# A change to a kernel

A Trainium2 kernel in raw Bass. Each change is traced through the code before it is run; then its result is given, and at the end why.

## The inputs

From the reference program:

~~~python
D_MODEL = 1024
BATCH = 1
SEQ = 128
DEPTH = 2
DEC_BATCH = 1
DEC_SEQ = 128
PAST_LEN = 128
GRID_W = 64
EPS = 1e-6
MIN_GATE = 1e-30
ROPE_BASE = 10000.0
Q_BLOCK = 128
H_DA = 8
DA_QK = 32
DA_V = 64
H_RET = 4
RET_DK = 64
RET_DV = 64
RET_CHUNK = 64
H_HG = 4
HG_DK = 64
HG_DV = 64
HG_CHUNK = 16
D_DA_QK = H_DA * 2 * DA_QK
D_DA_V = H_DA * DA_V
D_RET_QK = H_RET * RET_DK
D_RET_V = H_RET * RET_DV
D_HG_K = H_HG * HG_DK
D_HG_V = H_HG * HG_DV
IN_SPLITS = (D_DA_QK, D_DA_QK, D_DA_V,
             D_RET_QK, D_RET_QK, D_RET_V, D_RET_V,
             D_HG_K, D_HG_K, D_HG_K, D_HG_V, D_HG_V)
D_IN = 2 * D_DA_QK + D_DA_V + 2 * D_RET_QK + 2 * D_RET_V + 3 * D_HG_K + 2 * D_HG_V
D_MIX = D_DA_V + D_RET_V + D_HG_V
N_EXPERTS = 16
N_GROUPS = 4
EXPERTS_PER_GROUP = 4
TOP_K = 2
D_EXPERT = 512
MASKED_SCORE = -2.0
kernel_name = "hybrid_diffusion_prefix_step"
~~~

The reference program's inputs, by name, type and shape:

~~~text
x_prompt: float32 [1, 128, 1024]
x_sample: float32 [1, 128, 1024]
cache_k: float32 [1, 2, 128, 8, 2, 32]
cache_v: float32 [1, 2, 128, 8, 64]
state_ret: float32 [1, 2, 2, 4, 64, 64]
state_hgrn: float32 [1, 2, 2, 4, 64, 64]
c: float32 [1, 1024]
c_ctx: float32 [1024]
w_in: float32 [2, 1024, 3840]
w_out: float32 [2, 1024, 1024]
w_ada: float32 [2, 1024, 6144]
b_ada: float32 [2, 6144]
norm_mix: float32 [2, 1024]
norm_ffn: float32 [2, 1024]
da_qnorm: float32 [2, 32]
da_knorm: float32 [2, 32]
da_lambda: float32 [2, 4, 32]
da_subln: float32 [2, 64]
ret_decay: float32 [2, 2, 4]
ret_norm: float32 [2, 64]
hg_lb: float32 [2, 256]
hg_norm: float32 [2, 64]
w_router: float32 [1024, 16]
router_bias: float32 [16]
w_gate: float32 [2, 16, 1024, 512]
w_up: float32 [2, 16, 1024, 512]
w_down: float32 [2, 16, 512, 1024]
~~~

## The kernel

This version passes the check below. Parts that the changes do not touch are left out, as marked.

~~~python
import itertools
import math
from contextlib import ExitStack
import numpy as np
import concourse.bass as bass
from concourse import mybir
from concourse.alu_op_type import AluOpType as ALU
P = 128
D = 1024
KC = D // P
L = 2
NG = 2
# ... lines 13 to 15 left out
NE, DE = 16, 512
KE = DE // P
SLOTS = 64
# ... lines 19 to 21 left out
RING = 8
KH = KC // 2
BLK = 512
FAR = 1024.0
# ... lines 26 to 32 left out
GRID_W = 64
def host_constants():
# ... lines 35 to 50 left out
    at = [(32 * (2 * a + h), g) for h in range(2) for a in range(2) for g in range(NG)]
    c["pickm"] = np.stack([t == row + g for row, g in at], 1)
    at = [(32 * j, g) for j in range(4) for g in range(NG)]
    c["pickg"] = np.stack([(t == row + g) | (t == row + NG) for row, g in at], 1)
    rows = P // GRID_W
    inv = 10000.0 ** (-np.arange(DQ // 4) / (DQ // 4))
    ang = np.concatenate([np.repeat(np.arange(rows), GRID_W)[:, None] * inv, np.tile(np.arange(GRID_W), rows)[:, None] * inv], -1)
# ... lines 58 to 63 stand in the diff
    li = [0.8 - 0.6 * math.exp(-0.3 * l) for l in range(L)]
    c["lami"] = np.tile(np.array([[a, 1.0 - a] for a in li]).reshape(1, -1), (P, 1))
    return {k: np.ascontiguousarray(v, dtype=np.float32) for k, v in c.items()}
class Ledger:
# ... lines 68 to 70 left out
        self.count, self.found, self.where, self.turn = {}, {}, "start", 0
    def made(self, sem, label=None, n=1):
        key = (sem, self.where)
        self.count[key] = self.count.get(key, 0) + n
        if label is not None:
            self.found[(self.place(), *label)] = (sem, self.where, self.count[key])
        return self.where, self.count[key]
    def place(self):
        return (self.where, self.turn) if self.where[0] == "T" else self.where
    def value(self, sem, where, n, cum, turn):
# ... lines 81 to 85 left out
        if where[0] in "TA":
            v += t(f"L{l}")
        if t("T0"):
            rounds = turn if where[0] == "T" else cum[l + (where[0] == "A")]
            v = rounds * t("T0") + v
        return v
TURNS = NE // 2
SECTIONS = [f"{w}{l}" for l in range(L) for w in "LTA"] + ["end"]
class Counts:
    def __init__(self, led, sem):
        self.led, self.sem, self.l, self.t = led, sem, 0, 0
        self.cum = {0: 0}
        self.last = None
    def value(self, sem, where, n):
        return self.led.value(sem, where, n, self.cum, self.t)
    def find(self, label, l=None):
# ... lines 102 to 107 left out
    def before(self, sem, l=None):
        return self.value(sem, f"L{self.l if l is None else l}", 0)
    def of(self, *label, l=None):
        return self.sem(self.find(label, l)[0])
    def at(self, *label, l=None):
        return self.value(*self.find(label, l))
    def makes(self, *label):
        self.last = (label[0], *self.led.made(label[0], label))
        return self.sem(label[0])
    def last_value(self):
        return self.value(*self.last)
    def claim(self, b):
        where, n = self.led.made(f"bank{b}_claim")
        t = self.led.totals
        for w in SECTIONS:
            t[(f"bank{b}_free", w)] = t.get((f"bank{b}_full", w), 0)
        return self.value(f"bank{b}_free", where, n - 1)
    def fills(self, b, *label):
        self.led.made(f"bank{b}_full", label)
        return self.sem(f"bank{b}_full")
    def freed(self, read, *label):
        sem, where, n = self.find(read)
        sem = sem.replace("_full", "_free")
        if label:
            self.led.found[((where, self.led.turn) if where[0] == "T" else where, *label)] = (sem, where, n)
        self.last = (sem, where, n)
        return self.sem(sem)
    def bank(self, *read):
        return int(self.find(read)[0][4])
    def loads(self, s):
        where, n = self.led.made(f"slot{s}_turn")
# ... lines 139 to 142 left out
def build(nc, io, known, final=False):
# ... lines 144 to 146 left out
    led = Ledger(known)
    led.final = final
    ap = io["ap"]
    v = nc.vector
    with ExitStack() as ctx:
        sems = {}
        def S(name):
            if name not in sems:
                sems[name] = ctx.enter_context(nc.semaphore(name))
            return sems[name]
        def sb(name, *shape):
            return ctx.enter_context(nc.sbuf_tensor(name, [P, *shape], f32))
        ps = ctx.enter_context(nc.psum_tensor("ps", [P, 8, BLK], f32))
        ring = sb("ring", RING, KH, BLK)
        x = sb("x", NG, D)
        proj = sb("proj", NG, N_TOK)
        xs = sb("xs", NG, D)
        hnT = sb("hnT", KC, NG * P)
        modX, modG = sb("modX", BLK), sb("modG", L, BLK)
        modTs = sb("modT", L, 4, KC, NG)
        C = {}
# ... lines 168 to 174 left out
        mods = sb("mods", L * 7 * KC)
# ... lines 176 to 190 left out
        wrt, rbias = C["wrt"].rearrange("p (k e) -> p k e", k=KC), C["rbias"]
        lam, lams = sb("lam", 8), sb("lams", 2)
        decT, decin, decend = sb("decT", HR, P), sb("decin", 2, HR // 2, P), sb("decend", HR, 2)
        stat = sb("stat", NG, 64)
        sq, t1, nsq = sb("sq", D), sb("t1", D), sb("nsq", BLK)
# ... lines 196 to 198 left out
        A = sb("A", NG, HR, P)
        e2 = sb("e2", 2, BLK)
# ... lines 201 to 209 left out
        gt, seatno = sb("gt", NG, NE), sb("seatno", NG, NE)
        need = sb("need", 8)
        roundsf = sb("roundsf", L + 1)
        roundsi = ctx.enter_context(nc.sbuf_tensor("roundsi", [P, L + 1], mybir.dt.int32))
        rt = sb("rt", 14, NG, NE)
# ... lines 215 to 217 left out
        xT = pf[:, 4 * BLK:6 * BLK].rearrange("p (k s) -> p k s", k=KC)
        ys = pf[:, 6 * BLK:8 * BLK].rearrange("p (h n) -> p h n", h=2)
        seat, seatG, seatT = (pf[:, 4 * D + i * NG * P:4 * D + (i + 1) * NG * P].rearrange("p (g s) -> p g s", g=NG) for i in range(3))
        rows = xs[:].rearrange("p g (k q) -> p g k q", k=KC)
        gbuf1 = xy[:].rearrange("p a h t -> p a (h t)")
# ... lines 223 to 228 stand in the diff
        def half_blocks(a, lv, z):
            return a.rearrange("p h (n z b) -> p h n z b", z=2, b=1 << lv)[:, :, :, z]
        def block_products(lv):
# ... lines 232 to 252 left out
        def one(i):
            return slice(i, i + 1)
# ... lines 255 to 258 left out
        def _(sp):
# ... lines 260 to 262 left out
            for s in range(RING):
                sp.sem_inc(c.makes(f"slot{s}_used"), 1)
# ... lines 265 to 314 left out
        def _(pe):
            c = Counts(led, S)
            led.where = "start"
            n_slots, n_tr, owed = [0], [0], []
            def mm(*a, **k):
                ins = nc.tensor.matmul(*a, **k)
                return ins
            def pay(ins):
                if owed:
                    ins.then_inc(S(f"slot{owed.pop(0)}_used"), 1)
                return ins
            def slot():
                s = n_slots[0] % RING
                n_slots[0] += 1
                pe.wait_ge(S(f"slot{s}_loaded"), c.loads(s))
                return s
            def sweep(out, lhs, rhs, n, free_group=False):
                for k in range(n):
                    last = mm(out, lhs(k), rhs(k), start=(k == 0), stop=(k == n - 1), skip_group_check=free_group)
                    if k < n - 1:
                        pay(last)
                return last
            def step_pattern(i, d):
                return C["tri"][:, (2 * i + d) * P:(2 * i + d + 1) * P]
            def bank_of_transposes(label, sources, b=None):
                if b is None:
                    b = (0, 3)[n_tr[0] % 2]
                    n_tr[0] += 1
                pe.wait_ge(S(f"bank{b}_free"), c.claim(b))
                for i, src in enumerate(sources):
                    last = nc.tensor.transpose(ps[:, b, i * P:(i + 1) * P], src, C["ident"][:])
                    if i < len(sources) - 1:
                        pay(last)
                last.then_inc(c.fills(b, *label), 1)
            def by_feature(stage, rows):
                transposed(stage, rows)
                copied(stage)
            def transposed(stage, rows):
                for g in range(NG):
                    pe.wait_ge(c.of(rows, g), c.at(rows, g))
# ... lines 355 to 364 stand in the diff
            ada_done = [0, 0]
            def ada_step(l, what, k):
                b = 1
                if k == 0:
                    pe.wait_ge(S(f"bank{b}_free"), c.claim(b))
# ... lines 370 to 376 left out
                if k == KC - 1:
                    last.then_inc(c.fills(b, "ada", l, what), 1)
# ... lines 379 to 383 left out
            for l in range(L):
                c.l = l
                led.where = f"L{l}"
                def modulation_by_feature(l, norm, b=0):
                    pe.wait_ge(c.of("modX", l, norm), c.at("modX", l, norm))
                    pe.wait_ge(S(f"bank{b}_free"), c.claim(b))
                    mv = modX[:].rearrange("p (q k) -> p k q", k=KC)
                    for k in range(KC):
                        for h in range(2):
                            last = mm(ps[64 * h:64 * h + 64, b, 4 * k:4 * k + 4], mv[:, k, :], C["pickm"][:, 4 * h:4 * h + 4], start=True, stop=True)
                            if k < KC - 1:
                                pay(last)
                    last.then_inc(c.fills(b, "modT", l, norm), 1)
                if l == 0:
# ... lines 398 to 414 stand in the diff
                    pe.wait_ge(S(f"bank{b}_free"), c.claim(b))
                    return b
                def by_head(name, p, ss):
                    b = next_bank()
                    for hl in range(2):
                        h = 2 * p + hl
                        for k in range(KC):
                            for d in range(2):
                                col = 64 * h + (256 * d if name == "f" else 0)
                                last = mm(ps[64 * d:64 * d + 64, b, 256 * hl:256 * (hl + 1)], ring[:, ss[k // KH], k % KH, col:col + 64], hnT[:, k, :], start=(k == 0), stop=(k == KC - 1), skip_group_check=True)
                                if not (hl and k == KC - 1 and d):
                                    pay(last)
# ... lines 427 to 432 stand in the diff
                        for k in range(KC):
                            col = 256 * a + P * hp
                            last = mm(ps[:, b, 256 * hp:256 * (hp + 1)], ring[:, ss[k // KH], k % KH, col:col + P], hnT[:, k, :], start=(k == 0), stop=(k == KC - 1))
                            if not (hp and k == KC - 1):
                                pay(last)
                    last.then_inc(c.fills(b, "projP", "r", a), 1)
                    if a:
                        owed.extend(ss)
                def by_token(name, g, half, ss, b=None):
# ... lines 442 to 446 left out
                    if half:
                        last.then_inc(c.fills(b, "projP", name, g), 1)
# ... lines 449 to 451 left out
                def diagonal(g):
# ... lines 453 to 455 left out
                    pe.wait_ge(S(f"bank{b}_free"), c.claim(b))
                    for h in range(HR):
                        last = mm(ps[:, b, h * P:(h + 1) * P], X[:, h, tok(g)], Y[:, h, tok(g)], start=True, stop=True)
                    last.then_inc(c.fills(b, "hD", g), 1)
                def level(g, lv):
                    b = 4 + 2 * g
                    for r in range(2):
                        pe.wait_ge(S(f"bank{b + r}_free"), c.claim(b + r))
# ... lines 464 to 522 left out
                def da_values(g, p):
# ... lines 524 to 534 left out
                    last.then_inc(c.fills(b, "dao", g, p), 1)
                def ret_scores(g):
                    for hl in range(2):
                        pe.wait_ge(S(f"bank{4 + 2 * g + hl}_free"), c.claim(4 + 2 * g + hl))
                    pe.wait_ge(c.of("projS", "r", 0), c.at("projS", "r", 0))
                    pe.wait_ge(c.of("projS", "r", 1), c.at("projS", "r", 1))
                    for hp in range(2):
                        for hl in range(2):
                            q = slice(64 * hl, 64 * hl + 64)
                            last = mm(ps[:, 4 + 2 * g + hl, hp * P:(hp + 1) * P], rkT[q, hp, tok(g)], rqT[q, hp, tok(g)], start=True, stop=True)
                            if hp:
                                last.then_inc(c.fills(4 + 2 * g + hl, "rS", g, hl), 1)
                def ret_values(g):
# ... lines 548 to 558 left out
                    last.then_inc(c.fills(b, "ro", g), 1)
                blocks = {}
                def open_block(name):
                    blocks[name] = [slot(), slot()]
                    return blocks[name]
# ... lines 564 to 570 stand in the diff
                by_head("q", 0, ss)
                by_head("q", 1, ss)
                ada_behind("q")
# ... lines 574 to 597 left out
                b = by_token("i", 1, 0, ss)
                level(0, 6)
                level(1, 6)
# ... lines 601 to 607 stand in the diff
                hg_values(0)
                by_token("v", 0, 1, ss, b)
                da_scores(0, 0)
# ... lines 611 to 647 left out
                for n in range(4):
                    ss = [slot(), slot()]
                    for g in range(NG):
                        b = 4 + 2 * (n % 2) + g
                        pe.wait_ge(S(f"bank{b}_free"), c.claim(b))
# ... lines 653 to 679 stand in the diff
                pe.wait_ge(S("rounds"), l + 2)
                c.cum[l + 1] = count_of_rounds(pe, l + 1)
# ... lines 682 to 688 stand in the diff
                            pe.wait_ge(S(f"bank{half}_free"), c.claim(half))
# ... lines 690 to 696 stand in the diff
                                pair = [slot(), slot()]
                                pe.wait_ge(c.of("xTs", half), c.at("xTs", half))
                                for k in range(KH):
                                    for e, s in enumerate(pair):
                                        last = mm(ps[64 * e:64 * e + 64, 2 + i, :], xT[:, KH * half + k, 64 * e:64 * e + 64], ring[:, s, k, :], start=(half == 0 and k == 0), stop=(half == 1 and k == KH - 1), skip_group_check=True)
                                        if k == KH - 1 and not (half and e):
                                            last.then_inc(S(f"slot{s}_used"), 1)
                                        elif not (half and e and k == KH - 1):
# ... lines 705 to 710 stand in the diff
                        bank_of_transposes(("actT",), [act.rearrange("p (q k) -> p k q", k=KE)[:, k, :] for k in range(KE)], 0)
                        pe.wait_ge(c.of("actTs"), c.at("actTs"))
                        for h in range(2):
                            pe.wait_ge(S(f"bank{2 + h}_free"), c.claim(2 + h))
                        for half in range(2):
                            pair = [slot(), slot()]
                            rows_of = [ring[:, s].rearrange("p k n -> p (k n)").rearrange("p (k n) -> p k n", k=KE // 2) for s in pair]
                            for h in range(2):
                                for k in range(KE // 2):
                                    for e, s in enumerate(pair):
                                        kk = KE // 2 * half + k
                                        last = mm(ps[64 * e:64 * e + 64, 2 + h, :], actT[:, kk, 64 * e:64 * e + 64], rows_of[e][:, k, h * BLK:(h + 1) * BLK], start=(kk == 0), stop=(kk == KE - 1), skip_group_check=True)
                                        if h and k == KE // 2 - 1 and not (half and e):
                                            last.then_inc(S(f"slot{s}_used"), 1)
                                        elif not (half and e and k == KE // 2 - 1):
                                            pay(last)
                                if half:
# ... lines 728 to 738 stand in the diff
                    last.then_inc(c.fills(b, "y", b - 4), 1)
            assert not owed
        @block.vector
        def _(dve):
            c = Counts(led, S)
            led.where = "start"
            tt, ts, stt = v.tensor_tensor, v.tensor_scalar, v.scalar_tensor_tensor
            step = ["dve_step"]
            def st(ins, *label):
                ins.then_inc(c.makes(*(label or (step[0],))), 1)
                dve.wait_ge(S(c.last[0]), c.last_value())
            def red(out, in_, op=ALU.add):
                return v.tensor_reduce(out=out, in_=in_, axis=AX, op=op)
# ... lines 752 to 755 left out
            st(v.tensor_copy(roundsi[:], roundsf[:]), "rounds")
# ... lines 757 to 765 left out
            for l in range(L):
                c.l = l
                led.where = f"L{l}"
                modT = modTs[:, l]
# ... lines 770 to 776 stand in the diff
                    both = modTs[:, l, 2 * norm:2 * norm + 2]
                    tt(both.rearrange("p a k g -> p k a g"), ps[:, b, 0:2 * KC * NG].rearrange("p (k a g) -> p k a g", a=2, g=NG),
                       badaTs[:, l, 2 * norm:2 * norm + 2].rearrange("p a (k o) -> p k a o", o=1).broadcast_to([P, KC, 2, NG]), ALU.add).then_inc(c.freed(("modT", l, norm)), 1)
                    dve.wait_ge(S(c.last[0]), c.last_value())
                    st(stt(out=modTs[:, l, 2 * norm + 1], in0=modTs[:, l, 2 * norm + 1], scalar=1.0, in1=nrmTs[:, l, norm].rearrange("p (k o) -> p k o", o=1).broadcast_to([P, KC, NG]), op0=ALU.add, op1=ALU.mult), "modS", l, norm)
                normed("xn1")
                def shifted(stage, a):
                    if c.l or a:
                        dve.wait_ge(c.of("modS", l, a, l=l - (a == 0)), c.at("modS", l, a, l=l - (a == 0)))
                    for h in range(2):
                        dve.wait_ge(c.of(stage + "T", 0, h), c.at(stage + "T", 0, h))
# ... lines 788 to 791 left out
                        ins.then_inc(c.freed((stage + "T", 0, h), stage + "S", 0, h), 1)
                        dve.wait_ge(S(c.last[0]), c.last_value())
                if l == 0:
                    for h in range(2):
                        dve.wait_ge(c.of("hn1T", 0, h), c.at("hn1T", 0, h))
                        b = c.bank("hn1T", 0, h)
                        v.tensor_copy(hnT[:, KH * h:KH * (h + 1), 0:P], ps[:, b].rearrange("p (k t) -> p k t", k=KH)).then_inc(c.freed(("hn1T", 0, h)), 1)
                        dve.wait_ge(S(c.last[0]), c.last_value())
                    dve.wait_ge(c.of("mod_dma"), c.at("mod_dma"))
# ... lines 801 to 805 left out
                    for k in range(KC):
                        ins = ts(hnT[:, k, 0:P], hnT[:, k, 0:P], modT[:, 1, k, 0:1], modT[:, 0, k, 0:1], ALU.mult, ALU.add)
                        if k % KH == KH - 1:
                            ins.then_inc(c.makes("hn1S0", k // KH), 1)
# ... lines 810 to 816 left out
                    st(tt(lbt[:, 1], bound, lbin[:, 0], ALU.subtract))
                    st(ts(oml[:].rearrange("p l h -> p (l h)"), lbt[:].rearrange("p l h -> p (l h)"), -1.0, 1.0, ALU.mult, ALU.add))
                else:
# ... lines 820 to 826 stand in the diff
                    st(red(lam[:, 0:2], t1[:, 0:64].rearrange("p (a b) -> p a b", a=2)), "lamsum", 0)
                    dve.wait_ge(c.of("lamexp"), c.at("lamexp"))
                    st(tt(lam[:, 4:5], lam[:, 2:3], lam[:, 3:4], ALU.subtract))
# ... lines 830 to 846 left out
                def gates(p):
                    E, R = e2[:, p], F[:, 2 * p:2 * p + 2, :].rearrange("p h t -> p (h t)")
                    dve.wait_ge(c.of("projP", "f", p), c.at("projP", "f", p))
                    b = c.bank("projP", "f", p)
                    ts(E, ps[:, b], -80.0, None, ALU.max).then_inc(c.freed(("projP", "f", p), "zc", p), 1)
                    dve.wait_ge(S(c.last[0]), c.last_value())
# ... lines 853 to 884 left out
                    v.tensor_copy(proj[:, 0, T_OF[name]:T_OF[name] + BLK], ps[:, b]).then_inc(c.freed(("projP", name, 0), "projS", name, 0), 1)
# ... lines 886 to 892 left out
                def level(g, lv):
# ... lines 894 to 900 left out
                    for r in range(2):
                        bank = 4 + 2 * g + r
# ... lines 903 to 1040 left out
                tt(kd[:, 0].rearrange("p h (r d) -> p h r d", r=2), ps[:, c.bank("rkd"), 0:256].rearrange("p (h o d) -> p h o d", h=HR, o=1).broadcast_to([P, HR, 2, DR]), decend[:].rearrange("p h (r o) -> p h r o", o=1).broadcast_to([P, HR, 2, DR]), ALU.mult).then_inc(c.freed(("rkd",), "rkdS"), 1)
                dve.wait_ge(S(c.last[0]), c.last_value())
# ... lines 1043 to 1049 left out
                for g in range(1):
                    for h in range(2):
                        dve.wait_ge(c.of("mixT", g, h), c.at("mixT", g, h))
                        b = c.bank("mixT", g, h)
                        v.tensor_copy(hnT[:, 4 * h:4 * h + 4, g * P:(g + 1) * P], ps[:, b].rearrange("p (k t) -> p k t", k=4)).then_inc(c.freed(("mixT", g, h), "mixS", g, h), 1)
                        dve.wait_ge(S(c.last[0]), c.last_value())
                for n in range(4):
                    for g in range(NG):
                        sl = slice(n * 256, (n + 1) * 256)
                        dve.wait_ge(c.of("gate1"), c.at("gate1"))
                        dve.wait_ge(c.of("out", n, g), c.at("out", n, g))
                        tt(t1[:, 0:256], ps[:, 4 + 2 * (n % 2) + g, 0:256], gbuf1[:, g, sl], ALU.mult).then_inc(c.freed(("out", n, g)), 1)
                        dve.wait_ge(S(c.last[0]), c.last_value())
                        lab = ("x1", g) if n == 3 else ()
                        st(tt(x[:, g, sl], x[:, g, sl], t1[:, 0:256], ALU.add), *lab)
                normed("xn2")
                shifted("hn2", 1)
# ... lines 1067 to 1075 stand in the diff
                hi = rt[:, 3, :, 0:8].rearrange("p g (q a) -> p g q a", a=2)
                lo = rt[:, 4, :, 0:8].rearrange("p g (q a) -> p g q a", a=2)
                st(tt(hi, s4[:, :, :, :, 0], s4[:, :, :, :, 1], ALU.max))
# ... lines 1079 to 1099 left out
                first_best(rt[:, 9], "rank16", NE, rt[:, 12], rt[:, 11])
                st(tt(rt[:, 13], rt[:, 10], rt[:, 12], ALU.add), "picks", 0)
                st(tt(rt[:, 10], rt[:, 13], sc, ALU.mult))
# ... lines 1103 to 1129 stand in the diff
                    led.where = f"T{l}"
# ... lines 1131 to 1142 stand in the diff
                        tt(gs, ps[:, 2], ge, ALU.mult).then_inc(c.freed(("gu", 0)), 1)
                        dve.wait_ge(S(c.last[0]), c.last_value())
                        dve.wait_ge(c.of("gu", 1), c.at("gu", 1))
                        tt(act, ps[:, 3], gs, ALU.mult).then_inc(c.freed(("gu", 1), "act"), 1)
                        dve.wait_ge(S(c.last[0]), c.last_value())
                        dve.wait_ge(c.of("seatT"), c.at("seatT"))
                        v.tensor_copy(seatT, ps[:, 1, 0:NG * P].rearrange("p (g s) -> p g s", g=NG)).then_inc(c.freed(("seatT",), "seatTs"), 1)
                        dve.wait_ge(S(c.last[0]), c.last_value())
# ... lines 1151 to 1159 stand in the diff
                    for h in range(2):
                        sl = slice(h * BLK, (h + 1) * BLK)
                        dve.wait_ge(c.of("gate2"), c.at("gate2"))
                        dve.wait_ge(c.of("y", 2 * g + h), c.at("y", 2 * g + h))
                        tt(t1[:, 0:BLK], ps[:, 4 + 2 * g + h], gbuf2[:, g, sl], ALU.mult).then_inc(c.freed(("y", 2 * g + h)), 1)
                        dve.wait_ge(S(c.last[0]), c.last_value())
# ... lines 1166 to 1168 left out
        def _(acte):
            c = Counts(led, S)
            led.where = "start"
            def st(ins, *label):
                ins.then_inc(c.makes(*(label or (step[0],))), 1)
                acte.wait_ge(S(c.last[0]), c.last_value())
            act_ = nc.scalar.activation
            step = ["act_step"]
            def ex_(out, in_, scale=1.0, **k):
                return act_(out, in_, AF.Exp, scale=scale, **k)
# ... lines 1179 to 1182 left out
            def evac(read, out, *label, fn=None):
                acte.wait_ge(c.of(*read), c.at(*read))
                b = c.bank(*read)
                src = ps[:, b]
                (nc.scalar.copy(out, src) if fn is None else fn(src)).then_inc(c.freed(read, *label), 1)
                acte.wait_ge(S(c.last[0]), c.last_value())
# ... lines 1189 to 1196 left out
            for l in range(L):
# ... lines 1198 to 1208 left out
                def store(dst, src):
                    acte.dma_start(dst, src).then_inc(S("stored"), 16)
# ... lines 1211 to 1217 left out
                def shifted(stage, a):
                    acte.wait_ge(c.of("modS", l, a, l=l - (a == 0)), c.at("modS", l, a, l=l - (a == 0)))
                    for h in range(2):
                        acte.wait_ge(c.of(stage + "T", 1, h), c.at(stage + "T", 1, h))
# ... lines 1222 to 1225 left out
                        ins.then_inc(c.freed((stage + "T", 1, h), stage + "S", 1, h), 1)
                        acte.wait_ge(S(c.last[0]), c.last_value())
                if l == 0:
# ... lines 1229 to 1232 left out
                    for k in range(KC):
                        ins = act_(hnT[:, k, P:2 * P], hnT[:, k, P:2 * P], AF.Identity, bias=modT[:, 0, k, 1:2], scale=modT[:, 1, k, 1:2])
                        if k % KH == KH - 1:
                            ins.then_inc(c.makes("hn1S1", k // KH), 1)
# ... lines 1237 to 1240 left out
                else:
                    shifted("hn1", 0)
                def gate_rows():
                    evac(("ada", l, "g"), modG[:, l], "modG")
# ... lines 1245 to 1251 stand in the diff
                    st(ex_(rdec[:], rdec[:]), "rdec", 0)
                    led.found[(led.where, "rdec")] = led.found[(led.where, "rdec", 0)]
                    acte.wait_ge(c.of("rdecn", 0), c.at("rdecn", 0))
# ... lines 1255 to 1352 left out
                end_state(0, "r", "o_ret")
                squares_of(4, 20, "dao", 1, 1)
                for h in range(2):
# ... lines 1356 to 1365 stand in the diff
                    c.t = r
                    led.where = f"T{l}"
                    step[0] = "act_turn"
# ... lines 1369 to 1384 left out
        def _(pool):
            c = Counts(led, S)
            led.where = "start"
# ... lines 1388 to 1395 stand in the diff
            for l in range(L):
                c.l = l
                led.where = f"L{l}"
                if l:
                    for g in range(NG):
                        pool.wait_ge(c.of("mixed", g, l=l - 1), c.at("mixed", g, l=l - 1))
                loads = [(rowp[:], ap["rows"][one(l)].broadcast_to([P, N_ROW])), (ctx_[:], ap["ctx"][l]), (s0h[:], ap["s0h"][l])]
                for i in range(2):
# ... lines 1404 to 1409 stand in the diff
                led.made("params", ("params",), 16 * len(loads))
                if l:
                    pool.wait_ge(S("rounds"), l + 1)
                    c.cum[l] = count_of_rounds(pool, l)
                def put(ins, *label):
                    ins.then_inc(c.makes(*label), 1)
                    pool.wait_ge(S(c.last[0]), c.last_value())
# ... lines 1417 to 1435 left out
                for a in range(2):
                    for h in range(2):
                        row = 32 * (2 * a + h)
                        pool.dma_start(modG[row:row + NG, l], ap["b_ada"][one(l), (2 + 3 * a) * D + h * BLK:(2 + 3 * a) * D + (h + 1) * BLK].broadcast_to([NG, BLK]), accum_op=ALU.add).then_inc(S("bias"), 16)
                led.made("bias", ("bias",), 64)
                pool.wait_ge(c.of("bias"), c.at("bias"))
                for a in range(2):
                    for h in range(2):
                        row = 32 * (2 * a + h)
                        pool.dma_start(gates_out[l, a, :, h * BLK:(h + 1) * BLK], modG[row:row + NG, l]).then_inc(S("gates_out"), 16)
# ... lines 1446 to 1503 left out
~~~

## The check

Each version is built for the chip and then run in the instruction-level simulator with its race detector on. The run must end, and the outputs must be finite and agree with the reference within bounds. A version can fail by a data race, a semaphore race, a deadlock, NaN or inf, wrong values, a read of memory that it has not written, or a refusal by the build. The simulator fills memory that was never written with NaN and refuses most reads of bytes that still belong to an earlier tile. The race detector takes semaphore waits and drains, with what follows from them, as order. Queue order serves between TensorE's matmuls and transposes, except in the row-tile case below; on another engine it does not order a compute instruction's write after an earlier compute instruction's read, whatever the distance. It also counts as data races, when nothing orders them, two engines on one PSUM bank and 32-partition quadrant, reads included; two matmuls from different row tiles of one tiling mode into one bank and quadrant; and two Pool instructions in which different Q7 cores both read or both write the same 16 partitions, the cores being counted from each operand's start partition. A wait on an engine's compute instruction covers its earlier compute instructions. Most reads of SBUF or PSUM bytes last written under another tensor's name are refused, padding included.

## Change 1, to the kernel above

~~~diff
--- before.py
+++ after.py
@@ -58,6 +58,8 @@
     c["cos"] = np.repeat(np.cos(ang), 2, axis=1)
     sn = np.sin(ang)
     c["sin"] = np.stack([-sn, sn], -1).reshape(P, DQ)
+    c["ones"] = np.ones((P, P))
+    c["over"] = np.tile(np.array([[-1.0] + [float(i * SLOTS) for i in range(1, NG * P // SLOTS)]]), (P, 1))
     c["slot"] = np.tile(np.arange(SLOTS)[None], (P, 1))
     c["rank4"] = np.tile(np.arange(4, 0, -1)[None], (P, 1))
     c["rank16"] = np.tile(np.arange(NE, 0, -1)[None], (P, 1))
@@ -223,6 +225,8 @@
         gbuf2 = eP[:].rearrange("p a n -> p (a n)")[:, 0:NG * D].rearrange("p (g n) -> p g n", g=NG)
         swish_of = {"gg": sq[:, 0:BLK].rearrange("p (g n) -> p g n", g=NG), "rg": sq[:, BLK:D].rearrange("p (g n) -> p g n", g=NG)}
         zero = e2[:, 0, 0:BLK // 2]
+        diag = t1[:, BLK:BLK + NG * P].rearrange("p (g t) -> p g t", g=NG)
+        rexpT = e2[0:NE, 1, 0:NG * P]
         zeros = zero.bitcast(mybir.dt.bfloat16)
         def tok(g):
             return slice(g * P, (g + 1) * P)
@@ -355,10 +359,25 @@
                     xv = xs[:, g].rearrange("p (q k) -> p k q", k=KC)
                     for h in range(2):
                         bank_of_transposes((stage + "T", g, h), [xv[:, 4 * h + k, :] for k in range(4)])
+            def normalized(stage, factors):
+                for g in range(NG):
+                    pe.wait_ge(c.of(factors, g), c.at(factors, g))
+                    xv = x[:, g].rearrange("p (q k) -> p k q", k=KC)
+                    for h in range(2):
+                        b = (0, 3)[n_tr[0] % 2]
+                        n_tr[0] += 1
+                        pe.wait_ge(S(f"bank{b}_free"), c.claim(b))
+                        for k in range(KH):
+                            last = mm(ps[:, b, k * P:(k + 1) * P], xv[:, KH * h + k, :], diag[:, g, :], start=True, stop=True)
+                            if k < KH - 1:
+                                pay(last)
+                        last.then_inc(c.fills(b, stage + "T", g, h), 1)
+            def copied_group(stage, g):
+                for h in range(2):
+                    pe.wait_ge(c.of(stage + "S", g, h), c.at(stage + "S", g, h))
             def copied(stage):
                 for g in range(NG):
-                    for h in range(2):
-                        pe.wait_ge(c.of(stage + "S", g, h), c.at(stage + "S", g, h))
+                    copied_group(stage, g)
             for b in range(8):
                 pe.sem_inc(c.makes(f"bank{b}_free"), 1)
             pe.wait_ge(c.of("silT"), c.at("silT"))
@@ -398,17 +417,15 @@
                     for step in EARLY[0:5]:
                         ada_step(*step)
                     pe.wait_ge(c.of("begin_dma"), c.at("begin_dma"))
-                    transposed("hn1", "xn1")
+                    normalized("hn1", "xn1")
                     for step in EARLY[5:]:
                         ada_step(*step)
                     modulation_by_feature(0, 0)
                 else:
-                    transposed("hn1", "xn1")
-                if l:
-                    copied("hn1")
-                else:
-                    for g in range(NG):
-                        pe.wait_ge(c.of(f"hn1S{g}", 1), c.at(f"hn1S{g}", 1))
+                    normalized("hn1", "xn1")
+                def wait_for_input(g, half):
+                    label = ("hn1S", g, half) if l else (f"hn1S{g}", half)
+                    pe.wait_ge(c.of(*label), c.at(*label))
                 turn_of_banks = itertools.cycle((2, 3, 0))
                 def next_bank():
                     b = next(turn_of_banks)
@@ -427,6 +444,20 @@
                     last.then_inc(c.fills(b, "projP", name, p), 1)
                     if p:
                         owed.extend(ss)
+                def by_head_and_group(name, p, ss):
+                    b = next_bank()
+                    for g in range(NG):
+                        for hl in range(2):
+                            h = 2 * p + hl
+                            for k in range(KC):
+                                if not hl and not k % KH:
+                                    wait_for_input(g, k // KH)
+                                for d in range(2):
+                                    col = 64 * h + (256 * d if name == "f" else 0)
+                                    last = mm(ps[64 * d:64 * d + 64, b, 256 * hl + P * g:256 * hl + P * (g + 1)], ring[:, ss[k // KH], k % KH, col:col + 64], hnT[:, k, tok(g)], start=(k == 0), stop=(k == KC - 1), skip_group_check=True)
+                                    if not (g and hl and k == KC - 1 and d):
+                                        pay(last)
+                    last.then_inc(c.fills(b, "projP", name, p), 1)
                 def by_head_pair(a, ss):
                     b = next_bank()
                     for hp in range(2):
@@ -564,7 +595,7 @@
                 def ada_behind(name):
                     ada_steps(ADA_BEHIND[l]["fqabivsr".index(name)])
                 ss = open_block("f")
-                by_head("f", 0, ss)
+                by_head_and_group("f", 0, ss)
                 by_head("f", 1, ss)
                 ada_behind("f")
                 ss = open_block("q")
@@ -601,7 +632,8 @@
                 by_token("i", 1, 1, ss, b)
                 ada_behind("i")
                 da_transposes(0)
-                pe.wait_ge(c.of("later_dma"), c.at("later_dma"))
+                if not l:
+                    pe.wait_ge(c.of("later_dma"), c.at("later_dma"))
                 pe.wait_ge(c.of("params"), c.at("params"))
                 ss = open_block("v")
                 b = by_token("v", 0, 0, ss)
@@ -653,27 +685,38 @@
                         last = sweep(ps[:, b, 0:256], lambda k: hnT[:, k, g * P:(g + 1) * P], lambda k: ring[:, ss[k // KH], k % KH, 0:256], KC)
                         last.then_inc(c.fills(b, "out", n, g), 1)
                     owed.extend(ss)
-                transposed("hn2", "xn2")
+                if l + 1 < L:
+                    modulation_by_feature(l + 1, 0)
+                normalized("hn2", "xn2")
                 pe.wait_ge(c.of("zeroed"), c.at("zeroed"))
                 for b in range(4, 8):
                     pe.wait_ge(S(f"bank{b}_free"), c.claim(b))
                     mm(ps[:, b, :], zeros[:, 0:P], zeros[:, 0:BLK], start=True, stop=False, skip_group_check=True)
-                copied("hn2")
-                pe.wait_ge(S(f"bank{2}_free"), c.claim(2))
                 for g in range(NG):
-                    last = sweep(ps[:, 2, g * NE:(g + 1) * NE], lambda k: hnT[:, k, g * P:(g + 1) * P], lambda k: wrt[:, k, :], KC)
-                last.then_inc(c.fills(2, "router"), 1)
-                if l + 1 < L:
-                    modulation_by_feature(l + 1, 0)
+                    b = 2 - g
+                    pe.wait_ge(S(f"bank{b}_free"), c.claim(b))
+                    copied_group("hn2", g)
+                    last = sweep(ps[0:NE, b, 0:P], lambda k: wrt[:, k, :], lambda k: hnT[:, k, tok(g)], KC)
+                    last.then_inc(c.fills(b, "router", g), 1)
+                pe.wait_ge(S("bank2_free"), c.claim(2))
                 for g in range(NG):
-                    for h in range(2):
-                        bank_of_transposes(("rows", g, h), [hnT[:, 4 * h + k, g * P:(g + 1) * P] for k in range(4)])
+                    pe.wait_ge(c.of("rexp", g), c.at("rexp", g))
+                    last = nc.tensor.transpose(ps[:, 2, g * NE:(g + 1) * NE], rexpT[:, tok(g)], C["ident"][0:NE, 0:NE])
+                last.then_inc(c.fills(2, "routerT"), 1)
+                def row_bank(g, h):
+                    bank_of_transposes(("rows", g, h), [hnT[:, 4 * h + k, g * P:(g + 1) * P] for k in range(4)])
+                row_bank(0, 0)
+                row_bank(1, 0)
+                row_bank(0, 1)
                 pe.wait_ge(c.of("picks", 0), c.at("picks", 0))
                 pe.wait_ge(S("bank2_free"), c.claim(2))
-                mm(ps[:, 2, 0:NG * NE], step_pattern(1, 1), rt[:, 13].rearrange("p g e -> p (g e)"), start=True, stop=True)
-                for d in range(2):
-                    last = mm(ps[:, 2, NG * NE:2 * NG * NE], step_pattern(d, 0), rt[:, 13].rearrange("p g e -> p (g e)"), start=(d == 0), stop=(d == 1))
+                picked = rt[:, 13]
+                mm(ps[:, 2, 0:NG * NE], step_pattern(1, 1), picked.rearrange("p g e -> p (g e)"), start=True, stop=False, skip_group_check=True)
+                mm(ps[:, 2, NE:2 * NE], C["ones"][:], picked[:, 0], start=False, stop=True, skip_group_check=True)
+                for g in range(NG):
+                    last = mm(ps[:, 2, 2 * NE:3 * NE], C["ones"][:], picked[:, g], start=(g == 0), stop=(g == 1), skip_group_check=True)
                 last.then_inc(c.fills(2, "ahead"), 1)
+                row_bank(1, 1)
                 for g in range(NG):
                     for h in range(2):
                         pe.wait_ge(c.of("rowsS", g, h), c.at("rowsS", g, h))
@@ -682,7 +725,8 @@
                 with pe.Fori(c.cum[l], c.cum[l + 1]) as r:
                     c.t = r
                     led.where = f"T{l}"
-                    for t in range(TURNS):
+                    led.found[((led.where, 0), "seat", 0)] = ("seat", led.where, 0)
+                    def gather(t):
                         led.turn = t
                         pe.wait_ge(c.of("seat", 0), c.at("seat", 0))
                         for half in range(2):
@@ -690,7 +734,20 @@
                             for k in range(KH):
                                 for g in range(NG):
                                     last = mm(ps[:, half, k * P:(k + 1) * P], rows[:, g, KH * half + k, :], seat[:, g, :], start=(g == 0), stop=(g == 1))
+                                    if not (k == KH - 1 and g):
+                                        pay(last)
                             last.then_inc(c.fills(half, "xT", half), 1)
+                    def scatter(t):
+                        led.turn = t
+                        pe.wait_ge(c.of("seatTs"), c.at("seatTs"))
+                        for h in range(2):
+                            pe.wait_ge(c.of("ys", h), c.at("ys", h))
+                            for g in range(NG):
+                                last = pay(mm(ps[:, 4 + 2 * g + h, :], seatT[:, g, :], ys[:, h, :], start=False, stop=False, skip_group_check=True))
+                        return last
+                    gather(0)
+                    for t in range(TURNS):
+                        led.turn = t
                         for i in range(2):
                             pe.wait_ge(S(f"bank{2 + i}_free"), c.claim(2 + i))
                             for half in range(2):
@@ -705,6 +762,9 @@
                                             pay(last)
                             owed.append(pair[1])
                             last.then_inc(c.fills(2 + i, "gu", i), 1)
+                        if t:
+                            scatter(t - 1)
+                            led.turn = t
                         pe.wait_ge(c.of("seatG", 0), c.at("seatG", 0))
                         bank_of_transposes(("seatT",), [seatG[:, g, :] for g in range(NG)], 1)
                         pe.wait_ge(c.of("act"), c.at("act"))
@@ -728,11 +788,9 @@
                                     last.then_inc(c.fills(2 + h, "yP", h), 1)
                             if half:
                                 owed.append(pair[1])
-                        pe.wait_ge(c.of("seatTs"), c.at("seatTs"))
-                        for h in range(2):
-                            pe.wait_ge(c.of("ys", h), c.at("ys", h))
-                            for g in range(NG):
-                                pay(mm(ps[:, 4 + 2 * g + h, :], seatT[:, g, :], ys[:, h, :], start=False, stop=False, skip_group_check=True))
+                        if t + 1 < TURNS:
+                            gather(t + 1)
+                    scatter(TURNS - 1)
                 led.where = f"A{l}"
                 for b in range(4, 8):
                     last = mm(ps[:, b, :], zeros[:, 0:P], zeros[:, 0:BLK], start=False, stop=True, skip_group_check=True)
@@ -770,7 +828,7 @@
                 def normed(stage):
                     for g in range(NG):
                         dve.wait_ge(c.of(stage + "r", g), c.at(stage + "r", g))
-                        st(ts(xs[:, g], x[:, g], stat[:, g, 2:3], None, ALU.mult), stage, g)
+                        st(ts(diag[:, g], C["ident"][:], stat[:, g, 2:3], None, ALU.mult), stage, g)
                 def modulation_by_feature(l, norm):
                     dve.wait_ge(c.of("modT", l, norm), c.at("modT", l, norm))
                     b = c.bank("modT", l, norm)
@@ -820,7 +878,8 @@
                     shifted("hn1", 0)
                 def layer_constants():
                     dve.wait_ge(c.of("params"), c.at("params"))
-                    dve.wait_ge(c.of("later_dma"), c.at("later_dma"))
+                    if not l:
+                        dve.wait_ge(c.of("later_dma"), c.at("later_dma"))
                     st(v.tensor_copy(lams[:], C["lami"][:, l * 2:l * 2 + 2]))
                     st(tt(t1[:, 0:32], lamp[:, 0], lamp[:, 1], ALU.mult))
                     st(tt(t1[:, 32:64], lamp[:, 2], lamp[:, 3], ALU.mult))
@@ -1067,9 +1126,10 @@
                 if l + 1 < L:
                     modulation_by_feature(l + 1, 0)
                 G4 = lambda a: a.rearrange("p g (q e) -> p g q e", e=4)
-                dve.wait_ge(c.of("rexp"), c.at("rexp"))
+                dve.wait_ge(c.of("routerT"), c.at("routerT"))
                 sc, sel = rt[:, 1], rt[:, 2]
-                st(ts(rt[:, 3], rt[:, 0], 1.0, None, ALU.add))
+                ts(rt[:, 3].rearrange("p g e -> p (g e)"), ps[:, 2, 0:NG * NE], 1.0, None, ALU.add).then_inc(c.freed(("routerT",)), 1)
+                dve.wait_ge(S(c.last[0]), c.last_value())
                 st(v.reciprocal(sc, rt[:, 3]))
                 st(tt(sel, sc, rbias[:].rearrange("p (o e) -> p o e", o=1).broadcast_to([P, NG, NE]), ALU.add))
                 s4 = sel.rearrange("p g (q a z) -> p g q a z", a=2, z=2)
@@ -1103,27 +1163,23 @@
                 st(red(stat[:, 0, 0:NG], rt[:, 10]))
                 st(v.reciprocal(stat[:, 0, 2:4], stat[:, 0, 0:NG]))
                 st(tt(gt[:], rt[:, 10], stat[:, 0, 2:4].rearrange("p (g o) -> p g o", o=1).broadcast_to([P, NG, NE]), ALU.mult))
-                for g in range(NG):
-                    for h in range(2):
-                        if (2 * g + h) % 2:
-                            dve.wait_ge(c.of("rows", g, h), c.at("rows", g, h))
-                            b = c.bank("rows", g, h)
-                            v.tensor_copy(xs[:, g, h * BLK:(h + 1) * BLK], ps[:, b]).then_inc(c.freed(("rows", g, h), "rowsS", g, h), 1)
-                            dve.wait_ge(S(c.last[0]), c.last_value())
+                st(ts(rt[:, 9], rt[:, 13], -FAR, FAR, ALU.mult, ALU.add))
                 dve.wait_ge(c.of("ahead"), c.at("ahead"))
-                st(ts(rt[:, 9], rt[:, 13], -FAR, FAR, ALU.mult, ALU.add))
                 st(tt(seatno[:], rt[:, 9], ps[:, 2, 0:NG * NE].rearrange("p (g e) -> p g e", g=NG), ALU.add))
-                total = rt[:, 12]
-                v.tensor_copy(total, ps[:, 2, NG * NE:2 * NG * NE].rearrange("p (g e) -> p g e", g=NG)).then_inc(c.freed(("ahead",)), 1)
+                red(need[:, 0:1], ps[:, 2, 2 * NE:3 * NE], ALU.max).then_inc(c.freed(("ahead",)), 1)
                 dve.wait_ge(S(c.last[0]), c.last_value())
-                st(tt(seatno[:, 1], seatno[:, 1], total[:, 0], ALU.add))
-                st(tt(rt[:, 11, 0], total[:, 0], total[:, 1], ALU.add))
-                st(red(need[:, 0:1], rt[:, 11, 0], ALU.max))
-                for i in range(1, NG * P // SLOTS):
-                    st(ts(need[:, i:i + 1], need[:, 0:1], float(i * SLOTS), None, ALU.is_gt))
-                st(red(need[:, 4:5], need[:, 1:NG * P // SLOTS]))
-                st(stt(out=roundsf[:, one(l + 1)], in0=need[:, 4:5], scalar=1.0, in1=roundsf[:, one(l)], op0=ALU.add, op1=ALU.add))
-                st(v.tensor_copy(roundsi[:, one(l + 1)], roundsf[:, one(l + 1)]), "rounds")
+                n_over = NG * P // SLOTS
+                st(tt(need[:, 1:1 + n_over], C["over"][:], need[:, 0:1].broadcast_to([P, n_over]), ALU.is_lt))
+                st(red(need[:, 6:7], need[:, 1:1 + n_over]))
+                st(tt(roundsi[:, one(l + 1)], need[:, 6:7], roundsf[:, one(l)], ALU.add), "rounds")
+                by_seat = lambda a, g: a[:, g].rearrange("p (e s) -> p e s", e=2)
+                def at(a, g, t):
+                    return a[:, g, t * 2:t * 2 + 2].rearrange("p (e o) -> p e o", o=1).broadcast_to([P, 2, SLOTS])
+                def seats(t):
+                    for g in range(NG):
+                        st(tt(by_seat(seat, g), C["slot"][:].rearrange("p (o s) -> p o s", o=1).broadcast_to([P, 2, SLOTS]), at(seatno, g, t), ALU.is_equal), "seat", g - 1)
+                seats(0)
+                st(tt(roundsf[:, one(l + 1)], need[:, 6:7], roundsf[:, one(l)], ALU.add))
                 c.cum[l + 1] = count_of_rounds(dve, l + 1)
                 with dve.Fori(c.cum[l], c.cum[l + 1]) as r:
                     c.t = r
@@ -1131,12 +1187,19 @@
                     step[0] = "dve_turn"
                     for t in range(TURNS):
                         led.turn = t
-                        at = lambda a, g: a[:, g, t * 2:t * 2 + 2].rearrange("p (e o) -> p e o", o=1).broadcast_to([P, 2, SLOTS])
-                        by_seat = lambda a, g: a[:, g].rearrange("p (e s) -> p e s", e=2)
+                        if t:
+                            led.turn = t - 1
+                            dve.wait_ge(c.of("seatT"), c.at("seatT"))
+                            led.turn = t
                         for g in range(NG):
-                            st(tt(by_seat(seat, g), C["slot"][:].rearrange("p (o s) -> p o s", o=1).broadcast_to([P, 2, SLOTS]), at(seatno, g), ALU.is_equal), "seat", g - 1)
-                        for g in range(NG):
-                            st(tt(by_seat(seatG, g), by_seat(seat, g), at(gt, g), ALU.mult), "seatG", g - 1)
+                            st(tt(by_seat(seatG, g), by_seat(seat, g), at(gt, g, t), ALU.mult), "seatG", g - 1)
+                        dve.wait_ge(c.of("xT", 1), c.at("xT", 1))
+                        if t == TURNS - 1:
+                            ts(seatno[:], seatno[:], -float(SLOTS), None, ALU.add).then_inc(S("later_seats"), 1)
+                            dve.wait_ge(S("later_seats"), r + 1)
+                        led.turn = t + 1
+                        seats((t + 1) % TURNS)
+                        led.turn = t
                         dve.wait_ge(c.of("gexp"), c.at("gexp"))
                         st(ts(ge, ge, 1.0, None, ALU.add))
                         st(v.reciprocal(ge, ge))
@@ -1151,9 +1214,6 @@
                         dve.wait_ge(c.of("yP", 1), c.at("yP", 1))
                         v.tensor_copy(ys[:, 1], ps[:, 3]).then_inc(c.freed(("yP", 1), "ys", 1), 1)
                         dve.wait_ge(S(c.last[0]), c.last_value())
-                    led.where = "rounds"
-                    ts(seatno[:], seatno[:], -float(SLOTS), None, ALU.add).then_inc(S("later_seats"), 1)
-                    dve.wait_ge(S("later_seats"), r + 1)
                 step[0] = "dve_step"
                 led.where = f"A{l}"
                 for g in range(NG):
@@ -1245,7 +1305,8 @@
                     acte.sem_inc(c.makes("gate_rows"), 1)
                 def layer_constants():
                     acte.wait_ge(c.of("params"), c.at("params"))
-                    acte.wait_ge(c.of("later_dma"), c.at("later_dma"))
+                    if not l:
+                        acte.wait_ge(c.of("later_dma"), c.at("later_dma"))
                     acte.wait_ge(c.of("lamsum", 0), c.at("lamsum", 0))
                     st(ex_(lam[:, 2:4], lam[:, 0:2]), "lamexp", 0)
                     led.found[(led.where, "lamexp")] = led.found[(led.where, "lamexp", 0)]
@@ -1356,10 +1417,12 @@
                     evac(("mixT", 1, h), None, "mixS", 1, h, fn=lambda src: nc.scalar.copy(hnT[:, 4 * h:4 * h + 4, P:2 * P], src.rearrange("p (k t) -> p k t", k=4)))
                 squares("xn2")
                 shifted("hn2", 1)
-                evac(("router",), None, "rexp", fn=lambda src: ex_(rt[:, 0].rearrange("p g e -> p (g e)"), src[:, 0:NG * NE], -1.0))
+                for g in range(NG):
+                    evac(("router", g), None, "rexp", g, fn=lambda src: ex_(rexpT[:, tok(g)], src[0:NE, 0:P], -1.0))
                 acte.wait_ge(c.of("stored"), c.at("stored"))
-                for g in range(NG):
-                    evac(("rows", g, 0), xs[:, g, 0:BLK], "rowsS", g, 0)
+                for h in range(2):
+                    for g in range(NG):
+                        evac(("rows", g, h), xs[:, g, h * BLK:(h + 1) * BLK], "rowsS", g, h)
                 acte.wait_ge(S("rounds"), l + 2)
                 c.cum[l + 1] = count_of_rounds(acte, l + 1)
                 with acte.Fori(c.cum[l], c.cum[l + 1]) as r:
@@ -1388,8 +1451,7 @@
             g_ = nc.gpsimd
             for name, lot in (("cond_dma", [(condT[:], ap["cond"])]),
                               ("begin_dma", [(x[:, 0], ap["x_prompt"][0]), (x[:, 1], ap["x_sample"][0]), (C["begin"][:], ap["begin"])]),
-                              ("mod_dma", [(mods[:], ap["mods"])]),
-                              ("later_dma", [(C["later"][:], ap["later"])])):
+                              ("mod_dma", [(mods[:], ap["mods"])])):
                 for dst, src in lot:
                     pool.dma_start(dst, src).then_inc(S(name), 16)
                 led.made(name, (name,), 16 * len(lot))
@@ -1404,6 +1466,9 @@
                     q = slice(64 * i, 64 * i + 64)
                     loads += [(s0r[q, d].rearrange("p (hp hl) e -> p hl hp e", hl=2)[:, i], ap["s0r"][l, q, d]) for d in range(2)]
                 if not l:
+                    pool.wait_ge(c.of("ada", 0, "x"), c.at("ada", 0, "x"))
+                    pool.dma_start(C["later"][:], ap["later"]).then_inc(S("later_dma"), 16)
+                    led.made("later_dma", ("later_dma",), 16)
                     pool.wait_ge(c.of("s0r_zero"), c.at("s0r_zero"))
                 for dst, src in loads:
                     pool.dma_start(dst, src).then_inc(S("params"), 16)
~~~

### Trace

1. The diff, in order.
 - Host: constants `ones` [128,128] and `over` [128,4].
 - Views: `diag` = `t1` columns 512..767, and `rexpT` = `e2[0:16, 1, 0:256]`.
 - PE: `normalized` (x times diag into banks 0/3), `copied_group`, `wait_for_input` and `by_head_and_group`. `later_dma` is waited on only at l=0.
 - PE tail: `modulation_by_feature(l + 1, 0)` moves ahead of the hn2 products. The router goes to banks 2 and 1 transposed, with a transpose back into bank 2. The row banks are reordered and `ahead` uses `ones`.
 - PE turns: the gather is taken one turn ahead and the scatter one turn late.
 - DVE: `normed` writes `diag`. Scores come from PSUM, rounds from `over`, and seats are computed one turn ahead.
 - ACT: two router evacuations, and all four row banks.
 - Pool: the `later` load waits for `ada`.

2. Arithmetic of `normalized`. `mm(out, xv[:, KH*h+k, :], diag[:, g, :])` contracts over tokens: out[q,t] = sum over p of x[p,q]·diag[p,t] = x[t,q]·r[t]. Four outputs of 128 columns fill one 512-column bank. PE waits for `factors`, which DVE makes after writing `diag[:, g]`. The printed `t1` writes touch columns 0..511 only (0:64, 0:256, 0:BLK), so none of them reaches `diag`.

3. Split first projection. At l=0 the labels are `hn1S0` and `hn1S1` with half 0 or 1. Both are made at `k % KH == KH - 1` with `k // KH`. At l=1 they are `("hn1S", g, half)`. Each (g, hl) pair writes its own 128 columns. The two values of d write different partition halves through the same rows of the array, so they are column tiles. Each pair's `start` clears bits of the earlier, finished column groups in the bank. Those groups get no further accumulation, and only bits are cleared, not data.

4. Moved modulation. PE now runs, at l=0, `modulation_by_feature(l + 1, 0)` and then `normalized("hn2", "xn2")`. The first has the default `b=0`: it waits `S("bank0_free")` at `c.claim(0)`, writes bank 0 and signals `c.fills(0, "modT", 1, 0)`. Who frees bank 0, and when?

5. The only reader shown is DVE's `modulation_by_feature`, whose addition carries `.then_inc(c.freed(("modT", l, norm)), 1)`. On DVE the sequence is `normed("xn2")`, `shifted("hn2", 1)`, then `if l + 1 < L: modulation_by_feature(l + 1, 0)`. The last of these is unchanged context and directly follows `shifted`. The diff does not move it.

6. What does `shifted` need? For h in 0, 1 it runs `dve.wait_ge(c.of(stage + "T", 0, h), ...)`, so it needs hn2T(0,0) and hn2T(0,1). These are exactly PE's first two fills in `normalized`, on banks `(0, 3)[n_tr[0] % 2]`.
 - n_tr even: hn2T(0,0) goes to bank 0. PE stops at `pe.wait_ge(S("bank0_free"), c.claim(0))` before either fill.
 - n_tr odd: hn2T(0,0) goes to bank 3 and hn2T(0,1) to bank 0. PE stops before the second fill, and DVE stops at h=1.
 Two consecutive banks of this alternation always include 0, so parity does not matter.

7. Could the claim pass without the modT read? `claim` returns the free value for n-1, where n is this claim's number in the section, with earlier sections' frees equal to their fills. The start section adds one through `pe.sem_inc(c.makes(f"bank{b}_free"), 1)`. With f bank-0 fills before modT, the modT claim needs 1+f and gets it once those are read. The hn2T claim needs 2+f, while the semaphore holds 1+f until DVE frees modT. The body of `value` is partly left out. If it granted a fill of slack, every bank reuse in the passing kernel would be free to overwrite unread data. No other engine is shown freeing the missing count, since ACT's `evac` frees only fills that PE has already made.

8. The circle at l=0 is: PE waits for bank 0 from DVE's modT read; DVE reaches that read only after `shifted("hn2", 1)`; `shifted` waits for an hn2T fill that is behind PE's wait. In the former order the hn2 transposes came before PE's modulation, so DVE passed `shifted` first. At l=1 the call is skipped, but l=0 never ends.

9. Router. The sweep gives [16,128] in `ps[0:NE, b, 0:P]` for b = 2, 1. ACT writes `rexpT` at partitions 0..15. PE waits for each group's `rexp` label, then transposes that group's [16,128] to [128,16] with a 16x16 identity. Shapes and memories are legal. `zero` uses `e2[:, 0]` while `rexpT` uses `e2[:, 1]`, so they are apart.

10. Rounds. `over` = [-1, 64, 128, 192]. `is_lt` against need counts 1 plus the thresholds exceeded. For need = 70 that gives 2, equal to the old formula. `need[:, 1:5]` and column 6 fit the width of 8.

11. `ahead`. The first matmul sets bits on columns 0..31. The `ones` product on 16..31 accumulates group 0's totals with `start=False`. The later `start=True` on 32..47 clears bits only after those sums are complete. The values agree with the old `seatno[:, 1]` addition.

12. Turns. `gather(0)` has the registered value `("seat", led.where, 0)`, covered by the two seats made before the loop. For t=1..7 the seats come from turn t-1, and the wrap at t=7 uses the lowered `seatno`. DVE rewrites `seat` after `xT(1)` of that turn, so the gather has finished reading. `scatter(t-1)` precedes PE's seatT(t), and DVE overwrites `seatT` only after that fill. `ys` is rewritten after yP(t), which is later still. No fault is found there.

13. Weighing. The cycle in steps 4 to 8 is met at layer 0, before the router or the turns, on every schedule and for either bank parity. Nothing earlier in the printed lines fails. The forecast is that PE and DVE wait for each other on bank 0 and hn2T, and the run stops as a deadlock.

Verdict before the run: it deadlocks (chance of passing: 4 in 100).

### Result

The version deadlocked.

~~~text
DeadlockException: Deadlock detected!
simulate(): machine quiescent with 45 timeline(s) still parked — deadlock:
  core 0 I-1815: parked on SemWait { wait: SyncWait { sync_type: semaphore, id: 118, ant_name: Some("bank0_free"), wait_mode: sem_ge_imm, wait_value: Some(20), wait_reg: None }, receive_overhead_ns: 29 }
  core 0 I-200: parked on SemWait { wait: SyncWait { sync_type: semaphore, id: 100, ant_name: Some("slot0_used"), wait_mode: sem_ge_reg, wait_value: None, wait_reg: Some("SP_tmp_197") }, receive_overhead_ns: 0 }
  core 0 I-5616: parked on SemWait { wait: SyncWait { sync_type: semaphore, id: 129, ant_name: Some("bank0_full"), wait_mode: sem_ge_imm, wait_value: Some(20), wait_reg: None }, receive_overhead_ns: 7 }
[cut]
~~~

## Trying a fix

Steps 4 to 8 found this circle. `bank0_free` at 20 is PE's claim for an hn2T fill, with modT the unread nineteenth; `bank0_full` at 20 awaits that fill. `slot0_used` follows. Moving DVE's modT read before `shifted("hn2", 1)` matches PE's new order. The message is cut.

~~~diff
--- before.py
+++ after.py
@@ -1123,7 +1123,7 @@
                         st(tt(x[:, g, sl], x[:, g, sl], t1[:, 0:256], ALU.add), *lab)
                 normed("xn2")
-                shifted("hn2", 1)
                 if l + 1 < L:
                     modulation_by_feature(l + 1, 0)
+                shifted("hn2", 1)
                 G4 = lambda a: a.rearrange("p g (q e) -> p g q e", e=4)
                 dve.wait_ge(c.of("routerT"), c.at("routerT"))
~~~

PE fills modT before it needs `diag`, and DVE now reads modT before it needs hn2T, so bank 0 is freed in fill order. The hang lies at the twentieth claim, past the `modX` wait, so that input is ready. No count or space changes, and layer 1's factors use their own part of `modTs`. The main risk is a second fault in the reworked router or turns that never ran. Chance of passing: 85 in 100.

The patched version passed the check.

The run confirms that moving DVE's read alone breaks the circle, with modT still in bank 0 and PE's early call kept; the patched version was not run on a chip. This is a cure: the patch adds no wait and gives up no part of the change, though modT's read and its follow-up now stand ahead of DVE's hn2T reads. By the code, placing PE's call after `normalized("hn2", "xn2")` would also serve; no run tested that.

## Why change 1 failed

The deciding rule comes from the code: in-order instruction streams with a circular semaphore wait cannot proceed. The kernel before the change was protected because PE made the hn2 transposes and the router product before its modulation, so DVE could leave `shifted` first. The Trainium skill's page on debugging hangs names unsatisfiable semaphore waits as a cause of hangs, so a chip would hang too (not run).

The trace in hindsight. The forecast was right. Steps 5 to 8 decided it. Recounted, step 7's f is 18: the modT claim needs 19, the hn2T claim needs 20, and the semaphore holds 19. Step 7 rested on the partly left-out body of `value`; the printed wait values of 20 bear out that it gives no slack. The failing run stopped before the router and the turns, so it says nothing of steps 9 to 12. The patched version keeps the code of those steps, the router's transpose included, and passed.

To carry over. When a PSUM fill is moved earlier on TensorE, find the instruction that frees its bank and list what that engine waits for beforehand. If one of those waits is for a later fill that claims the same bank, or for anything else that TensorE issues behind such a claim, the two engines stop.
